# A change to a kernel

A Trainium2 kernel in raw Bass. Each change is traced through the code before it is run; then its result is given, and at the end why.

## The inputs

From the reference program:

~~~python
D_MODEL = 1024
BATCH = 1
SEQ = 512
DEPTH = 1
GLA_HEADS = 4
GLA_DK = 128
GLA_DV = 128
GLA_RANK = 16
GLA_TAU = 16.0
GLA_CHUNK = 64
CONV_CH = D_MODEL // 2
CONV_K = 3
SWA_Q_HEADS = 8
SWA_KV_HEADS = 2
SWA_HEAD_DIM = 64
SWA_WINDOW = 128
D_FF = 2816
FFN_CONV_K = 3
N_BRANCH = 3
EPS = 1e-6
MIX_SIZES = (
    GLA_HEADS * GLA_DK,
    GLA_HEADS * GLA_DK,
    GLA_HEADS * GLA_DV,
    GLA_HEADS * GLA_DV,
    GLA_RANK,
    CONV_CH,
    CONV_CH,
    CONV_CH,
    SWA_Q_HEADS * SWA_HEAD_DIM,
    SWA_KV_HEADS * SWA_HEAD_DIM,
    SWA_KV_HEADS * SWA_HEAD_DIM,
    N_BRANCH * D_MODEL,
)
D_IN_TOTAL = sum(MIX_SIZES)
N_META = 16
D_MIX = 2 * D_MODEL
HG_WIDTH = D_MIX // 2
HG_DK = 128
HG_HEADS = HG_WIDTH // 128
HG_DV = HG_WIDTH // HG_HEADS
HG_KEY = HG_HEADS * HG_DK
HG_CHUNK = 16
M2_WIDTH = D_MIX - HG_WIDTH
M2_HEADDIM = 64
M2_HEADS = M2_WIDTH // M2_HEADDIM
M2_STATE = 128
M2_GROUPS = 2
M2_HPG = M2_HEADS // M2_GROUPS
M2_GN = M2_GROUPS * M2_STATE
M2_CONV = 4
def setup_inputs(seed=0):
    out = dict(first_inputs(seed))
    for name, value in second_inputs(seed + 1).items():
        if name != "x":
            out[name + "_2"] = value
    return out
def setup_inputs(seed=0):
    import zlib
    import numpy as np
    out = dict(_drawn_inputs(seed))
    spreads = {}
    factors = {'gla_b_alpha': 8.0,
     'gla_norm_g': 7.108,
     'swa_sinks': 8.0,
     'g_ffn': 3.373,
     'hg_lb_logits_2': 8.0,
     'hg_norm_w_2': 3.248,
     'm2_conv_b_2': 3.42,
     'm2_d_2': 2.761,
     'ffn_conv_b_2': 4.798}
    for name, (base, spread) in spreads.items():
        noise = np.random.default_rng([zlib.crc32(name.encode()), seed]).standard_normal(out[name].shape)
        drawn = base * np.exp(spread * noise) if base else spread * noise
        out[name] = jnp.asarray(drawn.astype(out[name].dtype))
    for name, factor in factors.items():
        out[name] = (out[name] * factor).astype(out[name].dtype)
    return out
~~~

## The kernel

This version passes the check below. Parts that the changes do not touch are left out, as marked.

~~~python
from contextlib import ExitStack
import numpy as np
import concourse.bass as bass
from concourse import mybir
ALU = mybir.AluOpType
ACT = mybir.ActivationFunctionType
AXX = mybir.AxisListType.X
F32 = mybir.dt.float32
F32R = mybir.dt.float32r
I32 = mybir.dt.int32
P = 128
D = 1024
KD = D // P
SEQ = 512
META = 16
T2 = META + SEQ
BLK = 128
NBLK = SEQ // BLK
BANK = 512
EPS = 1e-6
GLA_H, GLA_C, GLA_RANK, GLA_TAU = 4, 64, 16, 16.0
SWA_G, SWA_T, SWA_HD, SWA_W = 2, 4, 64, 128
CONV_T = 4
FF = 2816
FT = FF // P
HG_H, HG_C, HG_S = 8, 32, 16
M2_T, M2_H, M2_G, M2_P = 8, 16, 2, 64
# ... lines 28 to 30 left out
USED = META - 2
UNIT = 128
PER = 8
RAW = 3
GA = KD * GLA_RANK
SPL = 3
AHEAD = SPL - 1
MERGE = [(m, br) for m in range(KD) for br in range(2)] + [(m, 2) for m in range(KD)]
# ... lines 39 to 43 left out
SSM_PIECES = {
    ("mb", 0): "taps mb 0", ("mc", 0): "silu mb 0; taps mc 0", ("mz", 0): "silu mc 0; dt 0", ("mx", 0): "zero 0; taps mx 0",
    ("oh", 0): "silu mx 0; bc 0", ("mx", 1): "a 0", ("mb", 1): "b 0; taps mx 1", ("oh", 1): "silu mx 1; c 0; taps mb 1",
    ("oh", 2): "silu mb 1; a 1", ("mx", 2): "b 1; taps mx 2", ("mc", 1): "silu mx 2; c 1", ("oh", 3): "a 2",
    ("mx", 3): "b 2; taps mc 1", ("mz", 2): "silu mc 1; c 2; taps mx 3", ("oh", 4): "silu mx 3; bc 1", ("oh", 5): "a 3",
    ("mx", 4): "b 3; taps mx 4", ("mz", 3): "silu mx 4; c 3", ("oh", 7): "a 4",
# ... lines 50 to 56 stand in the diff
         if p[:4] == "taps"]
CONVS = [(k, int(i)) for k, i in CONVS]
CONV_NO = {x: n + 1 for n, x in enumerate(CONVS)}
def plan():
    groups = []
    def full(kind, n, matrix, col, op="u", k=KD, k0=0, i0=0):
        groups.append((kind, n, [(matrix, k0 + i, col, op, i) for i in range(i0, i0 + k)]))
    o, at = {}, 0
# ... lines 65 to 86 left out
    hq, hf, hi, hg, mz, mx, mb, mc, dt = 0, 1024, 2048, 3072, 4096, 5120, 6144, 6400, 6656
# ... lines 88 to 95 left out
    for kind, t in SSM_ORDER:
# ... lines 97 to 107 left out
GROUPS, FIRST2 = plan()
NG = len(GROUPS)
FIRST_UNIT = [0]
# ... lines 111 to 114 left out
GROUP_OF = {(k, i): n for n, (k, i, _) in enumerate(GROUPS)}
ENDS = sorted({FIRST_UNIT[g + 1] - 1 for g in range(NG)}
              | {min(PER * (s + 1), len(UNITS)) - 1 for s in range(SLABS)})
END_NO = {u: n + 1 for n, u in enumerate(ENDS)}
# ... lines 119 to 123 left out
def slot_of(g):
    return g % SLOTS1 if g < FIRST2 else SLOTS1 + (g - FIRST2 + 1) % SLOTS2
# ... lines 126 to 133 left out
    kind = GROUPS[g][0]
    if g < FIRST2 or kind == "down2":
        return META, T2
    return (USED, T2) if kind in ("oh", "om", "up2", "hg", "mz") else (0, T2)
def base_of(g):
    n = columns(g)[1] - columns(g)[0]
    if g < FIRST2:
        return slot_of(g) * BANK
    first = 2 * BANK * (slot_of(g) - SLOTS1)
    return first if n <= BANK else first + BANK - halves(n)[0][1]
LINE = 64
def halves(n):
    half = 2 * -(-n // 4)
# ... lines 147 to 161 left out
def schedule():
    after = {g: [] for g in range(NG)}
    def put(kind, idx, *what):
        after[GROUP_OF[(kind, idx)]].extend(what)
# ... lines 166 to 189 left out
    last = GLA_H + HG_H - 1
# ... lines 191 to 193 left out
        after[g].sort(key=lambda s: s[0] == "prep")
# ... lines 195 to 199 left out
    for kind, which in (("wo", "g_ffn"), ("down", "norm1"), ("om", "norm2"), ("down2", "final")):
        at = [(1, k) if kind == "om" else k for k in range(KD)]
        for k in range(KD):
            where = at[min(k + 1, KD - 1)] if kind == "om" else at[k]
            if which != "final":
                put(kind, where, ("raw", (which, k)))
# ... lines 206 to 213 stand in the diff
        pieces = []
        for stage, *n in (x.split() for x in SSM_PIECES.get(where, "").split("; ") if x):
            if stage == "low":
                pieces.append(("low", GROUP_OF[where]))
                continue
            if stage in ("taps", "silu"):
                pieces.append((stage, (n[0], int(n[1]))))
                continue
            pieces.append(("ssm_" + stage, int(n[0])))
            if stage == "a" and int(n[0]) < 5:
# ... lines 224 to 233 stand in the diff
        if where[0] == "om":
            at[0:0] = pieces
        else:
            early = [x for x in pieces if x[0] == "silu"]
            at[0:0] = early
# ... lines 239 to 244 left out
    steps += [("slab", 1)] + [("square", ("g_mix", k)) for k in range(KD)] + [("ga", 0)]
    for g in range(NG):
        if GROUPS[g][:2] == ("gv", 0):
            steps.append(("norm", "g_mix"))
        steps.append(("group", g))
# ... lines 250 to 259 stand in the diff
for _kind, _i in STEPS:
    _new = []
    if _kind == "head_d" and _i < GLA_H:
        _new = [("y", _i)]
    if _kind == "head_v":
# ... lines 265 to 267 left out
    if _kind == "group":
        _k, _j, _ = GROUPS[_i]
# ... lines 270 to 273 left out
        TILE_NO[_t] = len(TILE_NO) + 1
# ... lines 275 to 278 left out
def norm_columns(which):
    return {"norm2": (USED, T2)}.get(which, (META, T2))
def program(nc, weights, w_ga, xT, metaT, params, consts, cmask, w_alpha, outT):
    with ExitStack() as ctx:
        def sb(name, shape, dt=F32, scope=ctx):
            return scope.enter_context(nc.sbuf_tensor(name, shape, dt))
        def sem(name):
            return ctx.enter_context(nc.semaphore(name))
        ps = ctx.enter_context(nc.psum_tensor("ps", [P, 8, BANK], F32))
        pf = ps[:].rearrange("p b n -> p (b n)")
        h_res = sb("h_res", [P, KD, T2])
# ... lines 290 to 292 left out
        w_hi = sb("w_hi", [P, SPL, PER * UNIT], F32R)
        w_lo = sb("w_lo", [P, SPL, PER * UNIT], F32R)
        par = sb("par", [P, NPAR])
        cst = sb("cst", [P, CW])
        ones = sb("ones", [P, P])
# ... lines 298 to 301 left out
        r_bc = sb("r_bc", [P, T2])
        gain1 = sb("gain1", [P, KD])
        full = sb("full", [P, 2, T2])
# ... lines 305 to 310 left out
        def pc(name, i=0, rows=P):
            return par[0:rows, PCOL[name] + i:PCOL[name] + i + 1]
        def carve(arena):
            at = [0]
# ... lines 315 to 337 left out
        a_hi = sb("a_hi", [P, FT, SEQ], F32R, s2)
        a_lo = sb("a_lo", [P, FT, SEQ], F32R, s2)
        ffn = sb("ffn", [P, 7, SEQ], F32, s2)
# ... lines 341 to 347 left out
        take, at = carve(arena1[:, :])
# ... lines 349 to 367 left out
        take, at = carve(arena2[:, :])
# ... lines 369 to 389 left out
        dt_t, ac_t, sp = (take(T2, at_=i * T2) for i in (3, 4, 9))
# ... lines 391 to 400 left out
        m_y = take(M2_T, T2, at_=o2)
# ... lines 402 to 417 left out
        m_z = [take(T2, at_=i * T2) for i in (6, 9)]
        m_sq = take(2, T2, at_=o2)
# ... lines 420 to 422 left out
        par_in, cst_in, meta_in, alpha_in = sem("par_in"), sem("cst_in"), sem("meta_in"), sem("alpha_in")
        ga_in, ga_hi_ok, ga_lo_ok, ga_end, ga_ok = (sem("ga_" + x) for x in ("in", "hi", "lo", "end", "ok"))
        first_in, first_hi_ok, first_lo_ok = (sem("first_" + x) for x in ("in", "hi", "lo"))
        gain_in, x_in = sem("gain_in"), [sem(f"x_in{i}") for i in range(KD)]
        w_in = [sem(f"w_in{i}") for i in range(RAW)]
        w_hi_ok, w_lo_ok, unit_end = sem("w_hi_ok"), sem("w_lo_ok"), sem("unit_end")
        acc_free = [sem(f"acc_free{i}") for i in range(SLOTS1 + SLOTS2)]
        dve_chain, act_chain, zeroed = sem("dve_chain"), sem("act_chain"), sem("zeroed")
# ... lines 431 to 436 stand in the diff
        gate2_ok = sem("gate2_ok")
        gain1_ok, gate_ok, up_ok = sem("gain1_ok"), sem("gate_ok"), sem("up_ok")
        out_ok, out_done = sem("out_ok"), sem("out_done")
        tile_lo = sem("tile_lo")
        act_part, silu_ok, f_ok = sem("act_part"), sem("silu_ok"), sem("f_ok")
        negb_ok, lbd_ok, lbe_ok, lb_ok = sem("negb_ok"), sem("lbd_ok"), sem("lbe_ok"), sem("lb_ok")
        pa_ok, sp_ok, cum_ok, exp_ok, ready = (sem(x) for x in ("pa_ok", "sp_ok", "cum_ok", "exp_ok", "ready"))
        sq_hi_ok, sq_lo_ok = sem("head_square_hi"), sem("head_square_lo")
        sc_turned, sc_ok = sem("scores_turned"), sem("scores_ok")
        st_a, st_b, st_c, st_d = sem("st_a"), sem("st_b"), sem("st_c"), sem("st_d")
        attn_ok, tok_ok, state_ok, o_ok, r_ok = (sem(x) for x in ("attn_ok", "tok_ok", "state_ok", "o_ok", "r_ok"))
        sw_s, sw_m, sw_e, sw_p, sw_t, sw_pt, sw_o = (sem(f"swa_{x}") for x in
                                                     ("scores", "max", "exp", "prob", "turned", "probT", "out"))
        sv_t, sv_ok, sw_hi, sw_lo = sem("sv_turned"), sem("sv_ok"), sem("swa_hi"), sem("swa_lo")
        ssm_sem = {x: sem("ssm_" + x) for x in
# ... lines 452 to 454 left out
        def acc(g, rows=P):
            c0, c1 = columns(g)
            return pf[0:rows, base_of(g):base_of(g) + c1 - c0]
        def product_done(eng, g):
            eng.wait_ge(unit_end, group_end(g))
        def evacuated(eng, g):
            eng.wait_ge(acc_free[slot_of(g)], TURN[g] + 1)
        def sums(which):
            c0, c1 = norm_columns(which)
            first = 7 * BANK if c1 - c0 <= BANK else 7 * BANK - halves(c1 - c0)[0][1]
# ... lines 465 to 476 left out
        def square_parts(n):
            if n < GLA_H:
                return g_osq, y_hi[:, n, :], y_lo[:, n, :]
            return h_osq[:, USED:], v_hi[:, n - GLA_H, :], v_lo[:, n - GLA_H, :]
        def main(v):
# ... lines 482 to 487 stand in the diff
            sp.dma_start(par[:, 0:KD], params[:, 0:KD]).then_inc(gain_in, 16)
            sp.dma_start(w_raw[:, RAW - 1, 0:GA], w_ga).then_inc(ga_in, 16)
            half = PER * UNIT // 2
            for k in range(KD):
                sp.dma_start(h_res[:, k, META:T2], x_v[:, k, :]).then_inc(x_in[k], 16)
                if k == 0:
                    sp.dma_start(w_raw[:, 0, 0:half], weights[0, :, 0:half]).then_inc(first_in, 16)
                if k == 2:
                    sp.dma_start(w_raw[:, 0, half:], weights[0, :, half:]).then_inc(w_in[0], 16)
            for s in range(1, SLABS):
                if s >= RAW:
                    sp.wait_ge(w_lo_ok, s - RAW + 1)
                if s == RAW - 1:
                    sp.wait_ge(ga_lo_ok, 1)
                n = min(PER, len(UNITS) - PER * s) * UNIT
                sp.dma_start(w_raw[:, s % RAW, 0:n], weights[s, :, 0:n]).then_inc(w_in[s % RAW], 16)
                if s == 1:
                    sp.dma_start(par[:, KD:], params[:, KD:]).then_inc(par_in, 16)
                if s == 2:
                    sp.dma_start(cst[:, :], consts[:, 0:CW]).then_inc(cst_in, 16)
                    sp.dma_start(seg64, consts[:, CW:CW + SEQ]).then_inc(cst_in, 16)
                    sp.dma_start(msk[:, :], cmask).then_inc(cst_in, 16)
                    for part in range(2):
# ... lines 511 to 529 stand in the diff
                    pool.wait_ge(ssm_sem["added"], 3 * (t // 4) + t % 4 - 1)
# ... lines 531 to 543 stand in the diff
            def mm(out, lhsT, rhs, start=True, stop=True):
                return nc.tensor.matmul(out, lhsT, rhs, start=start, stop=stop)
            def turn(out, x):
                k = x.shape[0]
                return nc.tensor.transpose(out, x, ident[0:k, 0:k])
            def group(g):
                if g == 0:
                    return
                kind, idx, units = GROUPS[g]
                c0, c1 = columns(g)
# ... lines 554 to 562 left out
                for n, (_, _, _, op, i) in enumerate(units):
# ... lines 564 to 569 left out
                    if op == "u":
                        which = "g_mix" if g < GROUP_OF[("up", (0, 0))] else "g_ffn" if g < FIRST2 else (
                            "norm2" if kind == "up2" else "norm1")
                        hi, lo = u_hi[:, i, u_columns(which, c0, c1)], u_lo[:, i, u_columns(which, c0, c1)]
                        pe.wait_ge(u_lo_ok, KD * NORMS.index(which) + i + 1)
                    elif op[0] == "y":
                        hi, lo = y_hi[:, 4 * int(op[1]) + i, :], y_lo[:, 4 * int(op[1]) + i, :]
# ... lines 577 to 580 left out
                    elif op == "m":
                        hi, lo = m_hi[:, i, :], m_lo[:, i, :]
                        pe.wait_ge(tile_lo, TILE_NO[("m", i)])
                    elif op == "a":
                        hi, lo = a_hi[:, i, :], a_lo[:, i, :]
                        pe.wait_ge(tile_lo, TILE_NO[("a" if kind == "down" else "a2", i)])
                    else:
                        hi, lo = v_hi[:, i, c0 - USED:c1 - USED], v_lo[:, i, c0 - USED:c1 - USED]
                        pe.wait_ge(tile_lo, TILE_NO[("v" if kind == "oh" else "v2", i)])
                    wh, wl = w_hi[:, s % SPL, w:w + rows], w_lo[:, s % SPL, w:w + rows]
# ... lines 591 to 601 left out
            def first_groups(_):
# ... lines 603 to 606 left out
                for k in range(KD):
                    at = u_columns("g_mix", META, T2)
                    hi, lo = u_hi[:, k, at], u_lo[:, k, at]
# ... lines 610 to 620 left out
                    if k == PER // 2:
                        pe.wait_ge(w_lo_ok, 1)
                    wh, wl = w_hi[:, 0, UNIT * k:UNIT * (k + 1)], w_lo[:, 0, UNIT * k:UNIT * (k + 1)]
                    for j, (wt, x) in enumerate(((wh, hi), (wl, hi), (wh, lo))):
                        last = mm(acc(0), wt, x, start=(k == 0 and j == 0), stop=(k == KD - 1 and j == 2))
                last.then_inc(unit_end, 1)
# ... lines 627 to 638 stand in the diff
                if which == "norm1":
                    pe.wait_ge(meta_sum, 1)
                    mm(ps[:, 5, 0:META], ones[:, :], ffn[:, 4, 0:META])
                    mm(ps[:, 6, :], ones[:, :], r_bc[:, 0:SEQ])
                    pe.wait_ge(scaled_sum, 1)
                    mm(ps[:, 7, :], ones[:, :], ffn[:, 0, :]).then_inc(sum_ok, 1)
# ... lines 645 to 647 left out
                last.then_inc(sum_ok, 1)
            def prep(n):
# ... lines 650 to 656 left out
            def head_a(n):
# ... lines 658 to 666 left out
                for b in range(NBLK):
                    at = b * BLK
# ... lines 669 to 686 left out
            def head_b(n):
# ... lines 688 to 758 left out
            def swa_c(n):
# ... lines 760 to 763 left out
                for i in range(2):
                    js = range(1 if b == 0 else 0, 2)
                    at = (2 * th + i) * BLK
                    for j in js:
                        for g in range(SWA_G):
                            lo = slice(SWA_HD * g, SWA_HD * (g + 1))
# ... lines 770 to 824 left out
            def ssm_c(t):
# ... lines 826 to 828 left out
                for b in range(NBLK):
                    out = [ps[rows, 4, b * P:(b + 1) * P] for rows in side]
                    for i, rows in enumerate(side):
                        mm(out[i], m_xt[:, 0, b, rows], m_at[:, i, b, :], stop=False)
                    for i, rows in enumerate(side):
                        mm(out[i], m_st[:, b, rows], m_er[:, i, META + b * BLK:META + (b + 1) * BLK], start=False)
                for i, rows in enumerate(side):
# ... lines 836 to 855 stand in the diff
            chain = [0]
            table = [None]
            def f(out, in_, func, **k):
                if func in (ACT.Tanh, ACT.Sigmoid, ACT.Silu):
                    table[0] = func
                return nc.scalar.activation(out, in_, func, **k)
            def exp_ln():
                if table[0] != "exp_ln":
                    nc.scalar.preload_act_table_set("natural_log_exp_and_others")
                    table[0] = "exp_ln"
            def link(ins):
                chain[0] += 1
                ins.then_inc(act_chain, 1)
                act.wait_ge(act_chain, chain[0])
            split = [0]
            def split_weights(g):
                split_until(min(SLABS, (FIRST_UNIT[g + 1] - 1) // PER + AHEAD + 1))
# ... lines 873 to 882 left out
            def group(g):
                split_weights(g)
                kind, i, _ = GROUPS[g]
# ... lines 886 to 903 left out
                elif kind in ("up", "up2"):
                    j, half = i
# ... lines 906 to 917 left out
                    else:
                        f(dst, x[:, META - USED:], ACT.Identity, scale=pc("fconv2", 3 * c + 2),
                          bias=pc("fconvb2", c)).then_inc(act_part, 1)
# ... lines 921 to 947 left out
            def ga_parts(_):
# ... lines 949 to 951 left out
            def first_slab(part):
# ... lines 953 to 956 left out
                else:
                    act.wait_ge(w_in[0], 16)
                    f(w_hi[:, 0, c], w_raw[:, 0, c], ACT.Copy).then_inc(w_hi_ok, 1)
                    split[0] = 1
            def raw(which_k):
# ... lines 962 to 967 left out
                c0, c1 = norm_columns(which)
                f(u_hi[:, k, u_columns(which, c0, c1)], h_res[:, k, c0:c1], ACT.Identity, scale=gain_of(which, k)).then_inc(u_hi_ok, 1)
            def raw_meta(_):
                act.wait_ge(meta_in, 16)
                for k in range(KD):
                    last = f(u_hi[:, k, 0:META], h_res[:, k, 0:META], ACT.Identity, scale=pc("norm1", k))
                last.then_inc(meta_hi_ok, 1)
            def root(out, x, n):
                link(f(out, x, ACT.Ln, scale=1.0 / n, bias=pc("eps")))
# ... lines 977 to 982 stand in the diff
                n = c1 - c0
                out = full[:, k % 2, 0:n] if k else r_bc[:, 0:n]
                if which == "norm2" and k:
                    act.wait_ge(tile_lo, TILE_NO[("v2", M2_T - 1)])
                    out = m_y[:, k, 0:n]
# ... lines 988 to 994 stand in the diff
                        act.wait_ge(sq2_added, k - 2)
                    f(ffn[:, 1 + k % 2 if k else 0, :], h_res[:, k, c0:c1], ACT.Square, scale=pc("g_final", k))\
                        .then_inc(sq2_ok, 1)
                    if k == 0:
                        act.wait_ge(meta_in, 16)
# ... lines 1000 to 1011 stand in the diff
                act.wait_ge(sum_ok, i + 1)
                if which == "norm1":
                    f(r_bc[:, 0:META], ps[:, 5, 0:META], ACT.Ln, scale=1.0 / D, bias=pc("eps"))
# ... lines 1015 to 1026 stand in the diff
            def prep(n):
                if n >= GLA_H:
                    split_weights(GROUP_OF[("hg", n - GLA_H)] + 1)
                else:
                    exp_ln()
# ... lines 1032 to 1038 left out
                    f(gt2, x, ACT.Relu, scale=-1.0, bias=negb[:, n:n + 1]).then_inc(sp_ok, 1)
# ... lines 1040 to 1057 left out
            def head_a(n):
# ... lines 1059 to 1067 left out
            def head_b(n):
# ... lines 1069 to 1071 left out
            def head_c(n):
# ... lines 1073 to 1086 left out
                x, hi, _ = square_parts(n)
# ... lines 1088 to 1181 left out
        def _(dve):
# ... lines 1183 to 1185 left out
            def link(ins):
                chain[0] += 1
                ins.then_inc(dve_chain, 1)
                dve.wait_ge(dve_chain, chain[0])
            def tt(out, a, b, op):
                return V.tensor_tensor(out, a, b, op)
# ... lines 1192 to 1197 left out
            def scaled(out, x, s, r):
                return V.scalar_tensor_tensor(out=out, in0=x, scalar=s, in1=r, op0=ALU.mult, op1=ALU.mult)
            def twice_silu(out, th, x):
                return V.scalar_tensor_tensor(out=out, in0=th, scalar=1.0, in1=x, op0=ALU.add, op1=ALU.mult)
            def parts(hi, lo, x):
                link(V.tensor_copy(hi, x))
                tt(lo, x, hi, ALU.subtract).then_inc(tile_lo, 1)
            low = [0]
            def low_weights(g):
                low_until(min(SLABS, (FIRST_UNIT[g + 1] - 1) // PER + AHEAD + 1))
            def low_until(until):
                for s in range(low[0], until):
                    n = min(PER, len(UNITS) - PER * s) * UNIT
                    dve.wait_ge(w_hi_ok, s + 1)
                    tt(w_lo[:, s % SPL, 0:n], w_raw[:, s % RAW, 0:n], w_hi[:, s % SPL, 0:n], ALU.subtract)\
                        .then_inc(w_lo_ok, 1)
                low[0] = max(low[0], until)
            def ga_parts(_):
# ... lines 1216 to 1219 left out
            def first_slab(part):
# ... lines 1221 to 1229 left out
            def finish_up():
# ... lines 1231 to 1246 left out
                    last.then_inc(up_ok, 1)
                    return
                link(last)
                dve.wait_ge(silu_ok, j + 1 + (0 if kind == "up" else FT + M2_T + 2 * M2_G))
                link(mul(ffn[:, 6, :], ffn[:, 4 + j % 2, :], dst))
# ... lines 1252 to 1257 stand in the diff
                    low_weights(g)
                free = acc_free[slot_of(g)]
                x = acc(g)
                n = columns(g)[1] - columns(g)[0]
                r = r_bc[:, USED:T2] if kind in ("hg", "mz") else r_bc[:, 0:n]
                product_done(dve, g)
                if g in ROOT_AT:
                    dve.wait_ge(rstd_ok, NORMS.index(ROOT_AT[g]) + 1)
                if g == 0:
                    mul(ga_sb[0:2 * GLA_RANK, :], ps[0:2 * GLA_RANK, 6, :], r[0:2 * GLA_RANK, :]).then_inc(ga_ok, 1)
                if kind == "gq":
                    if i:
                        dve.wait_ge(st_a, i)
                    scaled(qf1, x, float(P) ** -0.5, r).then_inc(free, 1)
                elif kind == "gk":
                    mul(kf1, x, r).then_inc(free, 1)
                elif kind in ("gv", "hi"):
                    if i:
                        dve.wait_ge(st_a, i if kind == "gv" else GLA_H + i)
# ... lines 1277 to 1311 left out
                elif kind == "y":
                    m, br = i
                    dve.wait_ge(gate_ok, MERGE.index(i) + 1)
                    gate, part, more = mrg[:, KD + MERGE.index(i) % 2, :], mrg[:, m, :], mrg[:, KD + 2, :]
                    twice_silu(more if br else part, gate, x).then_inc(free, 1)
                    if br:
                        dve.wait_ge(free, TURN[g] + 1)
                        last = tt(part, part, more, ALU.add)
                    if br == 2:
                        link(last)
                        parts(m_hi[:, m, :], m_lo[:, m, :], part)
                elif kind == "wo":
# ... lines 1324 to 1330 stand in the diff
                    tile = h_res[:, i, c0:c1]
                    tt(tile, x, tile, ALU.add).then_inc(free, 1)
                elif kind in ("up", "up2"):
                    mul(full[:, g % 2, 0:n], x, r).then_inc(free, 1)
                    pending[0] = g
                elif kind == "dt":
                    rows = slice(0, M2_R)
                    mul(sp[rows, :], x[rows, :], r[rows, :]).then_inc(free, 1)
# ... lines 1339 to 1352 left out
            def om_add(i):
                g2, m = i
                g = GROUP_OF[("om", i)]
                c0, c1 = columns(g)
# ... lines 1357 to 1375 left out
            def raw(which_k):
                which, k = which_k
                i = NORMS.index(which)
                c0, c1 = norm_columns(which)
# ... lines 1380 to 1382 left out
                at = u_columns(which, c0, c1)
                V.scalar_tensor_tensor(out=u_lo[:, k, at], in0=h_res[:, k, c0:c1], scalar=gain_of(which, k),
                                       in1=u_hi[:, k, at], op0=ALU.mult, op1=ALU.subtract).then_inc(u_lo_ok, 1)
            def raw_meta(_):
# ... lines 1387 to 1392 left out
            def square(which_k):
                which, k = which_k
                i = NORMS.index(which)
                c0, c1 = norm_columns(which)
                n = c1 - c0
                if k and which != "norm2" and (which, k) != ("final", KD - 1):
                    dve.wait_ge(sq_ok, KD * i + k + 1)
                    tt(r_bc[:, 0:n], r_bc[:, 0:n], full[:, k % 2, 0:n], ALU.add).then_inc(sq_added, 1)
                if which == "norm1" and k:
                    dve.wait_ge(sq2_ok, k + 1)
                    tt(ffn[:, 0, :], ffn[:, 0, :], ffn[:, 1 + k % 2, :], ALU.add).then_inc(sq2_added, 1)
                if which == "norm1" and k == 0:
                    dve.wait_ge(meta_sq, 1)
                    V.tensor_reduce(ffn[:, 4, 0:META], ffn[:, 3, 0:KD * META].rearrange("p (k t) -> p t k", t=META),
                                    AXX, ALU.add).then_inc(meta_sum, 1)
                if which == "norm1" and k == KD - 1:
# ... lines 1409 to 1428 stand in the diff
                    taps = slice(PCOL["m2conv"], PCOL["m2convb"] + 12)
                    V.tensor_scalar(par[:, taps], par[:, taps], 0.5, None, ALU.mult)
                    mul(gain1[:, :], par[:, PCOL["g_final"]:PCOL["g_final"] + KD],
                        par[:, PCOL["norm1"]:PCOL["norm1"] + KD]).then_inc(gain1_ok, 1)
                    V.tensor_scalar(negb, par[:, PCOL["b_alpha"]:PCOL["b_alpha"] + GLA_H], -1.0, None, ALU.mult)\
                        .then_inc(negb_ok, 1)
            def bounds(_):
                a, b = PCOL["lb0"], PCOL["lb1"]
                tt(lb, par[:, b:b + HG_H], par[:, a:a + HG_H], ALU.subtract).then_inc(lbd_ok, 1)
# ... lines 1438 to 1441 left out
                tt(lb, lb, lb1, ALU.add).then_inc(lb_ok, 1)
            def second_start(part):
# ... lines 1444 to 1455 left out
            def prep(n):
# ... lines 1457 to 1589 left out
            def swa_c(n):
# ... lines 1591 to 1594 left out
                hi = y_hi[:, to, b * BLK:(b + 1) * BLK]
# ... lines 1596 to 1654 left out
            def ssm_c(t):
                dve.wait_ge(S["C"], t + 1)
                madd(m_y[:, t, META:T2], m_x[:, t % 2, META:T2], pc("m2d", t), ps[:, 4, :])
                madd(m_y[:, t, 0:META], m_x[:, t % 2, 0:META], pc("m2d", t), ps[:, 7, 288:304]).then_inc(S["y"], 1)
            def ssm_gate(t):
                dve.wait_ge(act_part, PART_NO[GROUP_OF[("mz", t)]])
                gate = m_z[t % 2][:, USED:]
                link(twice_silu(gate, full[:, t % 2, USED:], gate))
                dve.wait_ge(S["y"], t + 1)
                half_mul(m_y[:, t, USED:], m_y[:, t, USED:], gate).then_inc(S["gated"], 1)
            def ssm_v2(t):
# ... lines 1666 to 1672 stand in the diff
            for kind, i in STEPS:
                if kind in stages:
                    V.drain()
                    stages[kind](i)
def constants():
# ... lines 1678 to 1691 left out
def lay_out(a):
# ... lines 1693 to 1701 left out
    for u, (name, k, col, _, _) in enumerate(UNITS):
# ... lines 1703 to 1707 left out
    def put(name, v):
        p[:, PCOL[name]:PCOL[name] + v.shape[1]] = v
# ... lines 1710 to 1742 left out
    out = nc.dram_tensor("outT", (D, SEQ), F32, kind="ExternalOutput").ap()
# ... lines 1744 to 1746 left out
~~~

## The check

Each version is built for the chip and then run in the instruction-level simulator with its race detector on. The run must end, and the outputs must be finite and agree with the reference within bounds. A version can fail by a data race, a semaphore race, a deadlock, NaN or inf, wrong values, a read of memory that it has not written, or a refusal by the build. The simulator fills memory that was never written with NaN and refuses most reads of bytes that still belong to an earlier tile.

## Change 1, to the kernel above

~~~diff
--- before.py
+++ after.py
@@ -50,7 +50,8 @@
     ("mx", 5): "b 4; v2 0; v2 1; v2 2; v2 3; taps mx 5", ("mz", 4): "silu mx 5; c 4", ("om", (0, 0)): "v2 4",
     ("om", (0, 1)): "a 5; out 1; am 5; low", ("mx", 6): "b 5; taps mx 6", ("mz", 5): "silu mx 6; c 5", ("om", (0, 2)): "v2 5",
     ("om", (0, 3)): "a 6; out 3; am 6; low", ("mx", 7): "b 6; taps mx 7", ("mz", 6): "silu mx 7; c 6", ("om", (0, 4)): "a 7; low; sq 6; am 7",
-    ("mz", 7): "b 7; low", ("om", (0, 5)): "v2 6", ("om", (0, 6)): "c 7; low", ("om", (0, 7)): "sum 1"}
+    ("mz", 7): "b 7; low", ("om", (0, 5)): "v2 6", ("om", (0, 6)): "c 7; low", ("om", (1, 0)): "sum 1"}
+OWN_PLACE = ((0, 1), (0, 3), (0, 6))
 SLAB_LATER = (("oh", 2), ("om", (0, 1)), ("om", (0, 3)))
 LOW_LATER = [x for x in SSM_PIECES if "low" in SSM_PIECES[x].split("; ")]
 CONVS = [tuple(p.split()[1:]) for x in [("mb", 0), ("mc", 0)] + SSM_ORDER for p in SSM_PIECES.get(x, "").split("; ")
@@ -206,8 +207,6 @@
             put(kind, where, ("square", (which, k)))
         if which == "norm1":
             put(kind, at[-1], ("bounds", 0))
-        if which == "norm2":
-            put(kind, at[-1], ("add_squares", which))
         put(kind, at[-1], ("norm", which))
     put("up", (2, 0), ("raw_meta", 0))
     for where in [("mb", 0), ("mc", 0)] + SSM_ORDER:
@@ -224,10 +223,10 @@
                 pieces.append(("ssm_am", int(n[0])))
             if stage == "c":
                 n = int(n[0])
-                pieces += [("ssm_sum", 0)] if n == 4 else []
+                pieces += [("ssm_sum", 0)] if n == 4 else [("ssm_out", 6)] if n == M2_T - 1 else []
                 pieces.append(("ssm_gate", n))
+                pieces += [("ssm_v2", n)] if n == M2_T - 1 else []
                 pieces += [("ssm_sq", n)] if n != 6 else []
-                pieces += [("ssm_v2", n)] if n == M2_T - 1 else []
             if where == ("oh", 2) and stage == "a":
                 pieces.append(("slab_behind", GROUP_OF[where]))
         at = after[GROUP_OF[where]]
@@ -250,10 +249,11 @@
         steps.extend(after[g])
     return steps
 STEPS = schedule()
+LAST_PARTS = (slice(0, SEQ // 2), slice(SEQ // 2, SEQ))
+POOL_TILES = 3
 NORMS = ["g_mix", "g_ffn", "norm1", "norm2", "final"]
 SUMS_AT = {GROUP_OF[("gv", 0)]: ("g_mix", 0), GROUP_OF[("up", (0, 0))]: ("g_ffn", 5),
-           GROUP_OF[("hf", 0)]: ("norm1", 6), GROUP_OF[("up2", (0, 1))]: ("norm2", 3),
-           GROUP_OF[("down2", KD - 1)]: ("seven", 12)}
+           GROUP_OF[("hf", 0)]: ("norm1", 6), GROUP_OF[("up2", (0, 1))]: ("norm2", 0)}
 ROOT_AT = {0: "g_mix", GROUP_OF[("up", (0, 0))]: "g_ffn", GROUP_OF[("hf", 0)]: "norm1",
            GROUP_OF[("up2", (0, 0))]: "norm2"}
 TILE_NO = {}
@@ -431,6 +431,7 @@
         sq_ok, sq_added, sum_ok, rstd_ok = sem("sq_ok"), sem("sq_added"), sem("sum_ok"), sem("rstd_ok")
         sq2_ok, sq2_added, meta_sq, meta_sum = sem("sq2_ok"), sem("sq2_added"), sem("meta_sq"), sem("meta_sum")
         first_rstd, scaled_sum = sem("first_rstd"), sem("scaled_sum")
+        half_end, last_ok, last_sq, last_sum, last_rstd = (sem("last_" + x) for x in ("half", "tile", "square", "sum", "root"))
         final_g, final_r, out2_ok = sem("final_gained"), sem("final_root"), sem("out2_ok")
         u_hi_ok, u_lo_ok = sem("u_hi_ok"), sem("u_lo_ok")
         meta_hi_ok, meta_lo_ok = sem("meta_hi_ok"), sem("meta_lo_ok")
@@ -482,6 +483,7 @@
             return v[:, META:T2].rearrange("p (b t) -> p b t", t=BLK)
         def gain_of(which, k):
             return gain1[:, k:k + 1] if which == "norm1" else pc(which, k)
+        out_v = outT.rearrange("(k p) t -> p k t", p=P)
         @block.sync
         def _(sp):
             x_v = xT.rearrange("(k p) t -> p k t", p=P)
@@ -511,19 +513,16 @@
                         rows = slice(GLA_RANK * part, GLA_RANK * (part + 1))
                         sp.dma_start(wal[rows, :], w_alpha).then_inc(alpha_in, 16)
                     sp.dma_start(h_res[:, :, 0:META], metaT.rearrange("(k p) t -> p k t", p=P)).then_inc(meta_in, 16)
-            out_v = outT.rearrange("(k p) t -> p k t", p=P)
-            for k in (2, 3, 4, 0, 5, 6, 1, 7):
-                if k < 2:
-                    sp.wait_ge(out2_ok, k + 1)
-                    sp.dma_start(out_v[:, k, :], ffn[:, k, :]).then_inc(out_done, 16)
-                else:
-                    sp.wait_ge(out_ok, k - 1)
-                    sp.dma_start(out_v[:, k, :], h_res[:, k, META:T2]).then_inc(out_done, 16)
-            sp.wait_ge(out_done, 16 * KD)
+            n = KD - POOL_TILES
+            for part, c in enumerate(LAST_PARTS):
+                for k0, k1 in ((3, 5), (5, 7), (7, 8)):
+                    sp.wait_ge(out_ok, n * part + k1 - POOL_TILES)
+                    sp.dma_start(out_v[:, k0:k1, c], h_res[:, k0:k1, META + c.start:META + c.stop]).then_inc(out_done, 16)
+            sp.wait_ge(out_done, 16 * 10)
         @block.gpsimd
         def _(pool):
             def ssm_sq(t):
-                if t % 4 == 0:
+                if t % 4 == 0 or t == M2_T - 1:
                     return
                 pool.wait_ge(ssm_sem["sq"], t + 1)
                 if t % 4 > 1:
@@ -531,13 +530,24 @@
                 total = m_sq[:, t // 4, USED:]
                 nc.gpsimd.tensor_tensor(total, total, m_z[t % 2][:, USED:], ALU.add).then_inc(ssm_sem["added"], 1)
             def last_tiles():
-                pool.wait_ge(final_g, 2)
-                pool.wait_ge(final_r, 1)
-                for k in range(2):
-                    nc.gpsimd.tensor_tensor(ffn[:, k, :], ffn[:, k, :], r_bc[:, 0:SEQ], ALU.mult).then_inc(out2_ok, 1)
+                pool.wait_ge(final_g, POOL_TILES)
+                for part, c in enumerate(LAST_PARTS):
+                    pool.wait_ge(final_r, part + 1)
+                    for k in range(POOL_TILES):
+                        nc.gpsimd.tensor_tensor(ffn[:, k, c], ffn[:, k, c], r_bc[:, c], ALU.mult).then_inc(out2_ok, 1)
+            def add_square(k):
+                i, n = NORMS.index("norm2"), T2 - USED
+                if k == 0:
+                    return
+                pool.wait_ge(sq_ok, KD * i + k + 1)
+                if k > 1:
+                    pool.wait_ge(sq_added, (KD - 1) * i + k - 1)
+                nc.gpsimd.tensor_tensor(r_bc[:, 0:n], r_bc[:, 0:n], m_y[:, k, 0:n], ALU.add).then_inc(sq_added, 1)
             for kind, i in STEPS:
                 if kind == "ssm_sq":
                     ssm_sq(i)
+                if kind == "square" and i[0] == "norm2":
+                    add_square(i[1])
             last_tiles()
         @block.tensor
         def _(pe):
@@ -627,12 +637,35 @@
             def seven_squares():
                 pe.wait_ge(sq_added, (KD - 1) * NORMS.index("final") + KD - 2)
                 mm(ps[:, 7, :], ones[:, :], r_bc[:, 0:SEQ], stop=False)
-            def last_square():
-                pe.wait_ge(sq_ok, KD * len(NORMS))
-                mm(ps[:, 7, :], ones[:, :], full[:, (KD - 1) % 2, 0:SEQ], start=False).then_inc(sum_ok, 1)
+            def last_square(part):
+                pe.wait_ge(last_sq, part + 1)
+                c = LAST_PARTS[part]
+                mm(ps[:, 7, c], ones[:, :], full[:, (KD - 1) % 2, c], start=False).then_inc(last_sum, 1)
+            def last_group(_):
+                g = NG - 1
+                units = GROUPS[g][2]
+                evacuated(pe, [k for k in range(g) if slot_of(k) == slot_of(g)][-1])
+                out = acc(g)
+                for part, c in enumerate(LAST_PARTS):
+                    for n, (_, _, _, _, i) in enumerate(units):
+                        u = FIRST_UNIT[g] + n
+                        s, w = u // PER, UNIT * (u % PER)
+                        if part == 0 and n == 12:
+                            seven_squares()
+                        if part == 1 and n == 6:
+                            last_square(0)
+                        if n == 0 or u % PER == 0:
+                            pe.wait_ge(w_lo_ok, s + 1)
+                        hi, lo = a_hi[:, i, c], a_lo[:, i, c]
+                        pe.wait_ge(tile_lo, TILE_NO[("a2", i)])
+                        wh, wl = w_hi[:, s % SPL, w:w + P], w_lo[:, s % SPL, w:w + P]
+                        for j, (wt, x) in enumerate(((wh, hi), (wl, hi), (wh, lo))):
+                            last = mm(out[:, c], wt, x, start=(n == 0 and j == 0), stop=(n == len(units) - 1 and j == 2))
+                        if part and u in END_NO:
+                            last.then_inc(unit_end, 1)
+                    if part == 0:
+                        last.then_inc(half_end, 1)
             def norm(which):
-                if which == "seven":
-                    return seven_squares()
                 first, n = sums(which)
                 pe.wait_ge(zeroed, 1)
                 pe.wait_ge(sq_added, (KD - 1) * (NORMS.index(which) + 1))
@@ -836,20 +869,28 @@
                     last = mm(ps[rows, 7, 288:304], m_xtm[0:META, 0, rows], m_atm[0:META, i, :])
                 last.then_inc(S["C"], 1)
             def ssm_sum(g):
-                pe.wait_ge(S["added"], 3 * (g + 1))
+                pe.wait_ge(S["added"], 3 + 2 * g)
                 pe.wait_ge(S["attn"], 5 if g == 0 else M2_T)
                 pe.wait_ge(S["state"], 5 if g == 0 else M2_T)
-                mm(ps[:, 5, :], ones[:, :], m_sq[:, g, META:T2])
-                mm(ps[:, 6, 384:386], ones[:, :], m_sq[:, g, USED:META]).then_inc(S["sum"], 1)
+                parts = [m_sq[:, g, :]]
+                if g:
+                    pe.wait_ge(S["sq"], M2_T)
+                    parts.append(m_z[(M2_T - 1) % 2])
+                for out, c0, c1 in ((ps[:, 5, :], META, T2), (ps[:, 6, 384:386], USED, META)):
+                    for j, x in enumerate(parts):
+                        last = mm(out, ones[:, :], x[:, c0:c1], start=(j == 0), stop=(j == len(parts) - 1))
+                last.then_inc(S["sum"], 1)
             def last_norm(which):
                 if which == "final":
-                    last_square()
+                    last_square(1)
             stages = {"norm": last_norm, "ga": first_groups, "group": group, "prep": prep, "head_a": head_a, "head_b": head_b,
                       "head_c": head_c, "head_d": head_d, "swa_v": lambda _: swa_v(), "swa_a": swa_a,
                       "swa_b": swa_b, "swa_c": swa_c, "ssm_dt": lambda _: ssm_dt(), "ssm_bc": ssm_bc,
                       "ssm_a": ssm_a, "ssm_b": ssm_b, "ssm_c": ssm_c, "ssm_sum": ssm_sum}
             for kind, i in STEPS:
-                if kind in stages:
+                if (kind, i) == ("group", NG - 1):
+                    last_group(i)
+                elif kind in stages:
                     stages[kind](i)
         @block.scalar
         def _(act):
@@ -977,6 +1018,10 @@
                 return f(out, out, ACT.Exp, scale=-0.5)
             def square(which_k):
                 which, k = which_k
+                if which == "final" and k == 0:
+                    exp_ln()
+                if which == "final" and k == KD - 1:
+                    return
                 i = NORMS.index(which)
                 residual_ready(act, which, k)
                 c0, c1 = norm_columns(which)
@@ -988,7 +1033,7 @@
                 elif k >= 3:
                     act.wait_ge(sq_added, (KD - 1) * i + k - 2)
                 f(out, h_res[:, k, c0:c1], ACT.Square).then_inc(sq_ok, 1)
-                if which == "final" and k < 2:
+                if which == "final" and k < POOL_TILES:
                     f(ffn[:, k, :], h_res[:, k, META:T2], ACT.Identity, scale=pc("final", k)).then_inc(final_g, 1)
                 if which == "norm1":
                     if k >= 3:
@@ -1000,12 +1045,13 @@
                         f(ffn[:, 3, 0:KD * META].rearrange("p (k t) -> p k t", t=META), h_res[:, :, 0:META],
                           ACT.Square).then_inc(meta_sq, 1)
             def norm(which):
+                if which == "final":
+                    return last_norm()
                 i = NORMS.index(which)
                 c0, c1 = norm_columns(which)
                 first, n = sums(which)
-                if which != "final":
-                    split_weights({"g_mix": GROUP_OF[("gv", 0)], "g_ffn": GROUP_OF[("up", (0, 0))],
-                                   "norm1": FIRST2, "norm2": GROUP_OF[("up2", (0, 0))]}[which])
+                split_weights({"g_mix": GROUP_OF[("gv", 0)], "g_ffn": GROUP_OF[("up", (0, 0))],
+                               "norm1": FIRST2, "norm2": GROUP_OF[("up2", (0, 0))]}[which])
                 exp_ln()
                 if which == "g_mix":
                     act.wait_ge(par_in, 16)
@@ -1015,12 +1061,22 @@
                     link(f(r_bc[:, META:T2], ps[:, 7, :], ACT.Ln, scale=1.0 / D, bias=pc("eps2")))
                     f(r_bc[:, :], r_bc[:, :], ACT.Exp, scale=-0.5).then_inc(rstd_ok, 1)
                     root(e2[:, 3, META:T2], ps[:, 6, :], D).then_inc(first_rstd, 1)
-                elif which == "final":
-                    link(f(r_bc[:, 0:n], ps[:, 7, :], ACT.Ln, scale=1.0 / D, bias=pc("eps")))
-                    f(ps[:, 6, :], r_bc[:, 0:n], ACT.Exp, scale=-0.5).then_inc(rstd_ok, 1)
-                    f(r_bc[:, 0:n], r_bc[:, 0:n], ACT.Exp, scale=-0.5).then_inc(final_r, 1)
                 else:
                     root(r_bc[:, 0:n], pf[:, first:first + n], D).then_inc(rstd_ok, 1)
+            def last_norm():
+                act.wait_ge(sq_added, (KD - 1) * NORMS.index("final") + KD - 3)
+                for part, c in enumerate(LAST_PARTS):
+                    tile = h_res[:, KD - 1, META + c.start:META + c.stop]
+                    act.wait_ge(last_ok, part + 1)
+                    f(full[:, (KD - 1) % 2, c], tile, ACT.Square).then_inc(last_sq, 1)
+                    act.wait_ge(last_sum, part + 1)
+                    link(f(r_bc[:, c], ps[:, 7, c], ACT.Ln, scale=1.0 / D, bias=pc("eps")))
+                    f(ps[:, 6, c], r_bc[:, c], ACT.Exp, scale=-0.5).then_inc(last_rstd, 1)
+                    f(r_bc[:, c], r_bc[:, c], ACT.Exp, scale=-0.5).then_inc(final_r, 1)
+                for part, c in enumerate(LAST_PARTS):
+                    for k0, k1 in ((0, 2), (2, POOL_TILES)):
+                        act.wait_ge(out2_ok, POOL_TILES * part + k1)
+                        nc.scalar.dma_start(out_v[:, k0:k1, c], ffn[:, k0:k1, c]).then_inc(out_done, 16)
             def bounds(_):
                 act.wait_ge(lbd_ok, 1)
                 f(lb, lb, ACT.Exp).then_inc(lbe_ok, 1)
@@ -1252,6 +1308,8 @@
                 parts(a_hi[:, j, :], a_lo[:, j, :], ffn[:, 6, :])
             def group(g):
                 finish_up()
+                if g == NG - 1:
+                    return low_weights(g)
                 kind, i, units = GROUPS[g]
                 late = kind == "om" or (kind, i) in (("mz", 4), ("mz", 7))
                 if not late:
@@ -1324,7 +1382,7 @@
                     c0, c1 = columns(g)
                     tile = h_res[:, i, c0:c1]
                     madd(tile, x, 0.5, tile).then_inc(free, 1)
-                elif kind == "om" and i not in ((0, 1), (0, 3)):
+                elif kind == "om" and i not in OWN_PLACE:
                     om_add(i)
                 elif kind in ("down", "oh", "down2"):
                     c0, c1 = columns(g)
@@ -1409,20 +1467,18 @@
                     dve.wait_ge(sq_added, (KD - 1) * (i + 1))
                     dve.wait_ge(sq2_added, KD - 1)
                     madd(ffn[:, 0, :], r_bc[:, 0:n], EPS, ffn[:, 0, :]).then_inc(scaled_sum, 1)
-            def add_squares(which):
-                i = NORMS.index(which)
-                c0, c1 = norm_columns(which)
-                total = r_bc[:, 0:c1 - c0]
-                for k in range(1, KD):
-                    dve.wait_ge(sq_ok, KD * i + k + 1)
-                    tt(total, total, m_y[:, k, 0:c1 - c0], ALU.add).then_inc(sq_added, 1)
-                    dve.wait_ge(sq_added, (KD - 1) * i + k)
             def norm(which):
                 if which == "final":
-                    dve.wait_ge(rstd_ok, NORMS.index(which) + 1)
-                    for k in range(2, KD):
-                        scaled(h_res[:, k, META:T2], h_res[:, k, META:T2], pc(which, k), ps[:, 6, :])\
-                            .then_inc(out_ok, 1)
+                    for part, c in enumerate(LAST_PARTS):
+                        at = slice(META + c.start, META + c.stop)
+                        if part == 0:
+                            dve.wait_ge(half_end, 1)
+                        else:
+                            product_done(dve, NG - 1)
+                        tt(h_res[:, KD - 1, at], acc(NG - 1)[:, c], h_res[:, KD - 1, at], ALU.add).then_inc(last_ok, 1)
+                        dve.wait_ge(last_rstd, part + 1)
+                        for k in range(POOL_TILES, KD):
+                            scaled(h_res[:, k, at], h_res[:, k, at], pc(which, k), ps[:, 6, c]).then_inc(out_ok, 1)
                 if which == "g_mix":
                     dve.wait_ge(par_in, 16)
                     V.memset(g_attn, 0.0)
@@ -1666,7 +1722,7 @@
                 dve.wait_ge(S["v2hi"], t + 1)
                 V.scalar_tensor_tensor(out=v_lo[:, t, :], in0=m_y[:, t, USED:], scalar=pc("m2norm", t), in1=v_hi[:, t, :],
                                        op0=ALU.mult, op1=ALU.subtract).then_inc(tile_lo, 1)
-            stages = {"ga_parts": ga_parts, "first_slab": first_slab, "raw": raw, "raw_meta": raw_meta, "slab": lambda s: low_until(s + 1), "square": square, "add_squares": add_squares, "norm": norm, "bounds": bounds, "second_start": second_start, "group": group, "prep": prep, "prep_sum": prep_sum, "head_a": head_a, "head_b": head_b,
+            stages = {"ga_parts": ga_parts, "first_slab": first_slab, "raw": raw, "raw_meta": raw_meta, "slab": lambda s: low_until(s + 1), "square": square, "norm": norm, "bounds": bounds, "second_start": second_start, "group": group, "prep": prep, "prep_sum": prep_sum, "head_a": head_a, "head_b": head_b,
                       "square_low": square_low, "head_d": head_d, "head_v": head_v, "hf_fin": hf_fin, "low": low_weights, "ssm_out": lambda m: om_add((0, m)), "ssm_am": ssm_am, "swa_a": swa_a, "swa_c": swa_c, "ssm_dt": ssm_dt,
                       "ssm_bc": ssm_bc, "ssm_a": ssm_a, "ssm_b": ssm_b, "ssm_c": ssm_c, "ssm_gate": ssm_gate,
                       "ssm_v2": ssm_v2, "ssm_zero": ssm_zero, "taps": conv1, "silu": conv2}
~~~

### Trace

**Step 1. The hunks in order.**
- `SSM_PIECES`: "sum 1" moves from `("om",(0,7))` to `("om",(1,0))`. `OWN_PLACE` adds `(0,6)`.
- `schedule`: `add_squares` goes. "c 7" emits `ssm_c 7, ssm_out 6, ssm_gate 7, ssm_v2 7, ssm_sq 7`.
- Constants: `LAST_PARTS` (0:256, 256:512) and `POOL_TILES = 3`. The norm2 sum moves to unit 0, and "seven" goes.
- New semaphores `last_*`. `out_v` is hoisted.
- SP: six output DMAs for tiles 3..7, then a wait for 160.
- Pool: `ssm_sq(7)` is dropped, `last_tiles` works in halves, and `add_square` is new, on `r_bc`, `m_y` and `sq_added`.
- PE: `last_group`, `last_square(part)`, `ssm_sum` with two addends in banks 5 and 6.
- ACT: final square and norm in halves, banks 7 and 6, and four DMAs.
- DVE: group NG-1 only prepares weights, and norm "final" evacuates `acc(NG-1)` by halves.

**Step 2. Pool counts for the SSM squares.** Pool now adds at t = 1, 2, 3, 5, 6. `3 * (t // 4) + t % 4 - 1` gives 1 and 2 for t = 2 and 3, and 4 for t = 6, after the add of t = 5 made 4. `ssm_sum(1)` waits `3 + 2 * g` = 5. Tile 7 is read straight from `m_z[1]` after `pe.wait_ge(S["sq"], M2_T)`. The matmul pairs are start/stop in bank 5, then start/stop in bank 6, so no group is open across another's clear. The ACT lines of `ssm_sq` are left out.

**Step 3. Does the later sum deadlock?** PE issues om(1,0), then `ssm_sum(1)`. Its inputs (attn 8, state 8, sq 8) come from pieces at om(0,6) or before. DVE may block in `om_add((1,0))` for the root, but everything the sum needs from DVE was issued earlier. `om_add((0,6))` now follows `ssm_c(7)`. PE reaches that `ssm_c` right after group (0,6), before it needs that slot. No cycle appears in the printed lines.

**Step 4. Norm2 squares on Pool.** Base values are 21 for `sq_added` and 24 for `sq_ok`. k = 1 waits `sq_ok` 26. k = 2 waits 27 and `sq_added` 22. k = 7 waits 32 and 27, and raises it to 28. PE waits 28 before summing. Could DVE overwrite `m_y` memory for up2 too soon? Its up2 product waits `rstd_ok` 4, which follows ACT's root, PE's sum and Pool's 28. Final DVE increments follow that chain too, so the two incrementers of `sq_added` do not mix. Pool's operands are all SBUF.

**Step 5. Are weights still resident for the second pass of `last_group`?** The group has 22 units. The visible matrix sizes make every group family a multiple of 8 units, so the start is 2 mod 8 and the group covers exactly three slabs, at n = 0..5, 6..13, 14..21. `SPL = 3`, so each keeps its own slot. No later slab overwrites them. The delayed `unit_end` increments occur only in part 1, at n = 5, 13, 21, which restores the usual three. The split of slab SLABS-1 needs only the end of SLABS-4, in the preceding group. No deadlock from that.

**Step 6. The sum in bank 7.** `seven_squares` waits 28 + 6 = 34 and starts bank 7 over all 512 columns. `last_square(0)` accumulates 0:256. ACT's Ln of part 0 is linked before the Square of part 1, whose `last_sq` 2 admits `last_square(1)`. So PE never writes bank 7 during ACT's read. ACT overwrites `full[:, 1]` only after `sq_added` 33, the add of k = 5. It overwrites `r_bc` only after `last_sum`, behind the PE read of `r_bc`.

**Step 7. Bank 6 in the final norm.** ACT writes `ps[:, 6, 0:256]`, then DVE reads it for k = 3..7. ACT's write of 256:512 needs `last_ok` 2, incremented by a DVE instruction after those five reads. The Trainium skill's PSUM page calls the VectorE queue strict FIFO, so the two accesses are ordered.

**Step 8. The accumulator of the last group.** `acc(NG-1)` has 512 columns from `base_of`: `first = 2 * BANK * (...)`, returned since `n <= BANK`. Both halves therefore lie in one 2 KiB bank, on all four quadrants. PE ends part 0 with `last.then_inc(half_end, 1)` and enters part 1 at once. For n = 0..5 its waits are `w_lo_ok` and `tile_lo`, both already met in part 0. That is 18 matmuls into `out[:, 256:512]`. DVE meanwhile passes `dve.wait_ge(half_end, 1)` and runs `tt(h_res[...], acc(NG-1)[:, c], ...)`, reading columns 0:256 of the same bank.

**Step 9. Does any wait hold PE back?** The first is `last_square(0)` at n == 6, on `last_sq` 1, after DVE's `last_ok` 1. It comes after those 18 matmuls, so it orders only the later units. No printed edge separates the DVE read from the first six units' writes. The bytes are disjoint, but the Trainium skill's PSUM page states that a TensorE write and a VectorE read in one bank and quadrant collide even at disjoint columns. The start flag of part 1 clears only bits, so the values of the first half would otherwise remain.

**Step 10. Output counts.** SP waits `out_ok` 2, 4, 5, then 7, 9, 10. DVE makes five per half. ACT waits `out2_ok` 2, 3, 5, 6, and Pool makes three per half. Six plus four DMAs give 160. `ffn[:, 2]` is written after down2 tile 2, once all up2 tiles are consumed. These close.

**Step 11. Weighing.** Semaphore counts, weight residency and memory reuse hold in what is printed. The open fault is the PE write against the DVE read in the accumulator's bank, with `half_end` as the only edge and PE streaming on. It should arise on every schedule. The remaining doubt is whether the detector judges by bank or by bytes. The forecast is a PSUM bank conflict, with a pass as the alternative.

Verdict before the run: it fails with a data race (chance of passing: 42 in 100).

### Result

The version failed with a data race.

~~~text
PsumBankConflict: PSUM bank conflict (core 0): DVE READ(ps) and the earlier PE WRITE(ps) both use PSUM bank 2, partitions 0-31, and nothing orders them: the earlier instruction is PE instruction #10410 and engine DVE is only synchronized with PE instructions through #10392.
Prior Instruction I-14170 :  PE Matmult out=[dt.float32@ps_set+1280:[[4096, 128], [1, 256]]] in=[dt.float32r@a_lo_set+2816:[[11264, 128], [1, 256]], dt.float32r@w_hi_set+896:[[3072, 128], [1, 128]]] start_tensor_calc=False stop_tensor_calc=False tile_size=(128, 128) tile_position=(0, 0)  update:S[unit_end]++1
Current Instruction I-21004 : DVE TensorTensor wait:S[last_half]>=1 out=[dt.float32@h_res_set+3712:[[4224, 128], [1, 256]]] in=[dt.float32@ps_set+1024:[[4096, 128], [1, 256]], dt.float32@h_res_set+3712:[[4224, 128], [1, 256]]] op=AluOpType.add  update:S[last_tile]++1
~~~

## Trying a fix

Step 8 found this fault. The message's prior PE instruction #10410 writes `ps_set+1280`, part 1; the DVE read starts at `ps_set+1024`, part 0. Both are bank 2. The wait on `last_half` covers PE only through #10392. The halves need separate banks, and the slot's second bank is idle.

~~~diff
--- before.py
+++ after.py
@@ -457,4 +457,7 @@
             c0, c1 = columns(g)
             return pf[0:rows, base_of(g):base_of(g) + c1 - c0]
+        def last_acc(part):
+            first = base_of(NG - 1) + part * BANK
+            return pf[:, first:first + BANK]
         def product_done(eng, g):
             eng.wait_ge(unit_end, group_end(g))
@@ -646,6 +649,6 @@
                 units = GROUPS[g][2]
                 evacuated(pe, [k for k in range(g) if slot_of(k) == slot_of(g)][-1])
-                out = acc(g)
                 for part, c in enumerate(LAST_PARTS):
+                    out = last_acc(part)
                     for n, (_, _, _, _, i) in enumerate(units):
                         u = FIRST_UNIT[g] + n
@@ -1476,5 +1479,5 @@
                         else:
                             product_done(dve, NG - 1)
-                        tt(h_res[:, KD - 1, at], acc(NG - 1)[:, c], h_res[:, KD - 1, at], ALU.add).then_inc(last_ok, 1)
+                        tt(h_res[:, KD - 1, at], last_acc(part)[:, c], h_res[:, KD - 1, at], ALU.add).then_inc(last_ok, 1)
                         dve.wait_ge(last_rstd, part + 1)
                         for k in range(POOL_TILES, KD):
~~~

Part 0 stays in bank 2 and part 1 goes to bank 3, so the DVE read and the continuing matmuls no longer share a bank. Bank 3 belongs to the same two-bank slot, whose earlier use is behind `evacuated`. Part 1 starts its own group there, and no semaphore count changes. The risk is a left-out user of bank 3, or a later fault in the final norm's banks 6 and 7 that this message hid. Both look unlikely. Chance of passing: 88 in 100.

The patched version stopped with an error in the simulator.

~~~text
RuntimeError: I-14240: start=False matmul into ps outside an open accumulation group in that PSUM bank (none started, already stopped, or the data belongs to another group): missing start=True?
~~~

### A second try, on top of the first

The bank 2 fault is gone; the first patch held, and a second fault it hid now shows. The message refuses matmul I-14240, which has `start=False` with no group open in its bank. From I-14170, unit 5 of part 1, the printed code leads there: a wait and `last_square(0)`, then sixteen units of a wait and three matmuls, two slab waits, and a wait before `last_square(1)` make 70 instructions. `seven_squares` opens one group in bank 7 over both halves. `last_square(0)` takes the default `stop=True` and closes it, so `last_square(1)` adds to a closed group. Step 6 missed this. Each half needs its own group. The second may start only after `last_sq` 2, which is behind ACT's linked Ln read of bank 7.

~~~diff
--- before.py
+++ after.py
@@ -638,9 +638,12 @@
                         last = mm(acc(0), wt, x, start=(k == 0 and j == 0), stop=(k == KD - 1 and j == 2))
                 last.then_inc(unit_end, 1)
-            def seven_squares():
+            def seven_squares(part):
                 pe.wait_ge(sq_added, (KD - 1) * NORMS.index("final") + KD - 2)
-                mm(ps[:, 7, :], ones[:, :], r_bc[:, 0:SEQ], stop=False)
+                c = LAST_PARTS[part]
+                mm(ps[:, 7, c], ones[:, :], r_bc[:, c], stop=False)
             def last_square(part):
                 pe.wait_ge(last_sq, part + 1)
+                if part:
+                    seven_squares(part)
                 c = LAST_PARTS[part]
                 mm(ps[:, 7, c], ones[:, :], full[:, (KD - 1) % 2, c], start=False).then_inc(last_sum, 1)
@@ -655,5 +658,5 @@
                         s, w = u // PER, UNIT * (u % PER)
                         if part == 0 and n == 12:
-                            seven_squares()
+                            seven_squares(part)
                         if part == 1 and n == 6:
                             last_square(0)
~~~

Bank 7 now sees two closed pairs, each a start and a stop over one half. The second start clears only bits, after ACT has read the first half. The second half of `r_bc` still holds the squares, because ACT overwrites it only after `last_sum` 2. No semaphore count changes. The remaining risk is a fault in the output stage, on Pool or in the ACT queue's DMAs, which no run has yet reached. Chance of passing: 87 in 100.

The patched version passed the check.

The pass confirms two banks for the accumulator and a group per half in bank 7. The patched version was not run on a chip. The first patch cures the bank conflict. The second only meets the simulator's group rule, and it issues the second half's `r_bc` sum only after `last_sq` 2. The bank split was not strictly needed, as the first try said: a PE wait on `last_ok` 1 before part 1's first write would also order bank 2. This is untried. The instructions listed between I-14170 and I-14240 number 69, not 70; the refused matmul is the seventieth. The output stage was not wholly unreached: `last_ok` 2 follows DVE's five first-half `scaled` calls.

## Why change 1 failed

The first rule is in the message and on the Trainium skill's PSUM page: two engines in one bank and quadrant need an order, even at disjoint columns. Before the change, DVE read this accumulator only after `product_done`, when PE had finished the whole tile. The fault is real on a chip too: the page measured `PSUM_COLLISION`, with wrong read data, for this engine pair when the streams overlap (this kernel was not run there).

The second run shows another rule, the simulator's: a matmul with `start=False`, as `mm` issues it here, must fall in a group that is still open in its bank. Before the change, `seven_squares` opened one group and a single `last_square` closed it. The change calls `last_square` twice, and its first call already stops the group. By the same page the stop flag has no observable effect on hardware and the bits stay set, so on a chip that second add would still accumulate. The bank conflict alone is the fault that a chip would meet.

The trace in hindsight. Steps 8 and 9 decided the first fault: one bank for both halves, `half_end` as the only edge, and 18 matmuls before the first blocking wait. Step 5 rested on left-out sizes for "the start is 2 mod 8"; `w_hi_set+896` together with `a_lo_set+2816` confirms it, because n = 5 is place 7 of its slab. Step 2 left the ACT lines of `ssm_sq` open. The result settles step 11's doubt: for these two engines in PSUM the detector judges by bank and quadrant, not by bytes.

Step 6 rightly ordered PE and ACT in bank 7, but did not follow the start and stop flags there as step 2 did for banks 5 and 6. The default `stop=True` of the first `last_square` was therefore missed, and the first fault hid it. The bank 6 order of step 7 and the output counts of step 10 stand unchanged in the patched version.

To carry over. When a change splits one PSUM accumulator by columns so that another engine can read the first part while TensorE fills the second, check that the parts lie in different banks, or that a wait orders every later write behind the read. Then follow the start and stop flags of each part: the simulator can refuse the second part's add to a group that the first part has closed.
